# A change to a kernel

A Trainium2 kernel in raw Bass for eight cores. Each change is traced through the code before it is run; then its result is given, and at the end why.

## The inputs

From the reference program:

~~~python
D_MODEL = 2048
BATCH = 8
SEQ = 2048
DEPTH = 2
HEAD_DIM = 128
MIX_HEADS = D_MODEL // HEAD_DIM
MLA_HEADS = MIX_HEADS // 2
NSA_HEADS = MIX_HEADS // 4
MOBA_HEADS = MIX_HEADS - MLA_HEADS - NSA_HEADS
MIX_WIDTH = (MLA_HEADS + NSA_HEADS + MOBA_HEADS) * HEAD_DIM
ROPE_THETA = 500000.0
PARTIAL_ROT = HEAD_DIM // 4
QBLK = 128
MLA_Q_RANK = 512
MLA_KV_RANK = 512
MLA_NOPE = 128
MLA_ROPE = 64
MLA_V = HEAD_DIM
NSA_CMP_LEN = 32
NSA_CMP_STRIDE = 16
NSA_CMP_HIDDEN = HEAD_DIM
NSA_SEL_LEN = 64
NSA_SEL_TOPK = 16
NSA_WINDOW = 512
NSA_FORCE_SCORE = 1.0e4
MOBA_BLOCK = 256
MOBA_TOPK = 3
MOBA_QCHUNK = 64
MEM_LEN = 256
MEM_HEADS = 4
D_FF = 4 * D_MODEL
DEEPNORM_ALPHA = (2 * DEPTH) ** 0.25
DEEPNORM_BETA = (8 * DEPTH) ** -0.25
IN_WIDTH = sum(IN_SPLITS)
kernel_name = 'hybrid_mla_nsa_moba_deepnorm'
def setup_inputs(seed: int = 0) -> dict:
    key = jax.random.key(seed)
    ks = jax.random.split(key, 24)
    L, D = DEPTH, D_MODEL
    f32 = jnp.float32
    def w(k, shape, fan_in, scale=1.0):
        return jax.random.normal(k, shape, f32) * (scale * fan_in ** -0.5)
    def gain(k, shape):
        return 1.0 + 0.02 * jax.random.normal(k, shape, f32)
    def bias(k, shape):
        return 0.02 * jax.random.normal(k, shape, f32)
    return {
        'x': jax.random.normal(ks[0], (BATCH, SEQ, D), f32),
        'mem': jax.random.normal(ks[1], (BATCH, MEM_LEN, D), f32),
        'ln_in_g': gain(ks[2], (D,)),
        'ln_in_b': bias(ks[3], (D,)),
        'w_in': w(ks[4], (L, D, IN_WIDTH), D),
        'mla_q_norm': gain(ks[5], (L, MLA_Q_RANK)),
        'mla_kv_norm': gain(ks[6], (L, MLA_KV_RANK)),
        'mla_w_uq': w(ks[7], (L, MLA_Q_RANK, MLA_HEADS * (MLA_NOPE + MLA_ROPE)), MLA_Q_RANK),
        'mla_w_ukv': w(ks[8], (L, MLA_KV_RANK, MLA_HEADS * (MLA_NOPE + MLA_V)), MLA_KV_RANK),
        'nsa_cmp_w1': w(ks[9], (L, 2, NSA_CMP_LEN * HEAD_DIM, NSA_CMP_HIDDEN), NSA_CMP_LEN * HEAD_DIM),
        'nsa_cmp_w2': w(ks[10], (L, 2, NSA_CMP_HIDDEN, HEAD_DIM), NSA_CMP_HIDDEN),
        'nsa_cmp_pos': 0.1 * jax.random.normal(ks[11], (L, 2, NSA_CMP_LEN, HEAD_DIM), f32),
        'w_out': w(ks[12], (L, MIX_WIDTH, D), MIX_WIDTH, DEEPNORM_BETA),
        'ln1_g': gain(ks[13], (L, D)),
        'ln1_b': bias(ks[14], (L, D)),
        'mem_wq': w(ks[15], (L, D, D), D),
        'mem_wkv': w(ks[16], (L, D, 2 * D), D),
        'mem_wo': w(ks[17], (L, D, D), D, DEEPNORM_BETA),
        'ln2_g': gain(ks[18], (L, D)),
        'ln2_b': bias(ks[19], (L, D)),
        'mlp_w1': w(ks[20], (L, D, D_FF), D),
        'mlp_w2': w(ks[21], (L, D_FF, D), D_FF, DEEPNORM_BETA),
        'ln3_g': gain(ks[22], (L, D)),
        'ln3_b': bias(ks[23], (L, D)),
    }
~~~

## The kernel

This version passes the check below. Parts that the changes do not touch are left out, as marked.

~~~python
import ml_dtypes
import numpy as np
import concourse.bass as bass
import concourse.mybir as mybir
from concourse.bass_utils import run_bass_kernel_spmd
F32 = mybir.dt.float32
BF16 = mybir.dt.bfloat16
AF = mybir.ActivationFunctionType
ALU = mybir.AluOpType
AX = mybir.AxisListType
D = 2048
S_ = 2048
NT = 16
DEPTH = 2
INW = 3916
DFF = 8192
ALPHA = (2 * DEPTH) ** 0.25
NEG = -30000.0
def _rope_tab(dim):
# ... lines 20 to 26 left out
    P = np.zeros((dim, dim), np.float32)
# ... lines 28 to 101 left out
class Own:
    def __init__(self, sem):
        self.sem = sem
        self.n = 0
    def mark(self, ins):
        self.n += 1
        ins.then_inc(self.sem, 1)
class Arena:
    def __init__(self, nc, phase, base):
        self.nc, self.phase, self.at = nc, phase, base
# ... lines 112 to 120 left out
SLABS = [(0, 512), (512, 512), (1088, 512), (1600, 512), (2112, 268), (2380, 512), (2892, 512), (3404, 512)]
JOBS = (
# ... lines 123 to 146 left out
        for n, (kt, lo, hi) in enumerate(tiles):
# ... lines 148 to 156 left out
def make_plans():
    plans = {}
    count = dict(no=0, item=0, misc=0, out=0)
    def add(plan, kind, h, c):
# ... lines 161 to 245 left out
def build_program():
    nc = bass.Bass("TRN2", target_bir_lowering=False)
    pe, act, dve, pool, sp = nc.tensor, nc.scalar, nc.vector, nc.gpsimd, nc.sync
# ... lines 249 to 259 left out
    PT = dscr("PT", [25 * 128, S_], BF16)
# ... lines 261 to 264 left out
    ps = [nc.alloc_psum_tensor(f"ps{i}", [128, 512], F32) for i in range(8)]
    pst = [b[:, :].bitcast(BF16) for b in ps]
    def sem(name):
        return nc.alloc_semaphore(name)
    def sems(name, n):
        return [nc.alloc_semaphore(f"{name}{i}") for i in range(n)]
    phase_bar = sem("phase_bar")
    const_ld = sem("const_ld")
    gb_ld = sem("gb_ld")
# ... lines 274 to 280 stand in the diff
    x0_ld = sem("x0_ld")
    slab_ld = sems("slab_ld", 2)
# ... lines 283 to 287 left out
    pt_st = sems("pt_st", 2)
    vt_st = sems("vt_st", 2)
    ng_st = sem("ng_st")
    at_sc, at_exp, at_pv, at_fin = sem("at_sc"), sem("at_exp"), sem("at_pv"), sem("at_fin")
# ... lines 292 to 299 stand in the diff
    wb_ld = sems("wb_ld", 4)
    pl_mm, pl_res = sem("pl_mm"), sem("pl_res")
# ... lines 302 to 308 stand in the diff
    m1_mm, m1_max, m1_sq, m2_mm, m2_add = sem("m1_mm"), sem("m1_max"), sem("m1_sq"), sem("m2_mm"), sem("m2_add")
    y8_ld, y8_st, h8_st = sems("y8_ld", 8), sems("y8_st", 8), sem("h8_st")
    dve_own = Own(sem("dve_own"))
    act_own = Own(sem("act_own"))
    def dma(e, s, out, in_):
        e.dma_start(out=out, in_=in_).then_inc(s, 16)
# ... lines 315 to 318 left out
    ident = glob.t("ident", [128, 128], BF16)
    tri = glob.t("tri", [128, 128], BF16)
    anti = glob.t("anti", [128, 128], BF16)
    acc0 = glob.t("acc0", [128, 512], F32)
    small = glob.t("small", [128, 64], F32)
    XT = glob.t("XT", [128, 2, 16, 1024], BF16)
    def xt(kt, a, b):
        return XT[:, a // 1024, kt, a % 1024:(b - 1) % 1024 + 1]
    def xts(k0, k1, a, b):
        return XT[:, a // 1024, k0:k1, a % 1024:(b - 1) % 1024 + 1]
    X0 = glob.at - 65536
# ... lines 330 to 340 stand in the diff
              junk=at("li_junk", 64, [128, D], BF16), hb=[at(f"li_hb{i}", 68 + 4 * i, [128, D], BF16) for i in range(2)])
    MT = dict(mf=at("mt_mf", 24.5, [128, 2, D], F32), mb=at("mt_mb", 40.5, [128, 2, D], BF16), mT=at("mt_mT", 48.5, [128, 16, 256], BF16))
    U0 = 88.5
    ML = dict(kr=at("ml_kr", 0, [128, S_], BF16), cqT=at("ml_cqT", 24.5, [128, 4, S_], BF16), ckT=at("ml_ckT", 40.5, [128, 4, S_], BF16),
# ... lines 345 to 347 left out
    A = Arena(nc, "ml", B2 + int(U0 * 1024))
# ... lines 349 to 354 left out
    A = Arena(nc, "pj", B2 + int(U0 * 1024))
# ... lines 356 to 362 left out
    A = Arena(nc, "pjv", cn_at)
# ... lines 364 to 368 left out
    NS = dict(w1=[at(f"ns_w1{i}", 24.5 + 8 * i, [128, 32, 128], BF16) for i in range(2)],
              src=[at(f"ns_src{i}", k, [128, S_], BF16) for i, k in enumerate((40.5, 44.5, 64.5, 68.5))],
# ... lines 371 to 379 left out
    A = Arena(nc, "ns", B2 + 126 * 1024)
    NS.update(ng=A.t("ng", [128, 16, 12], F32), imp=A.t("imp", [128, 8, 32], F32), biasT=[A.t(f"biasT{i}", [128, 512], BF16) for i in range(2)],
              kcT=A.t("kcT", [128, 128], BF16), vcaug=A.t("vcaug", [128, 161], BF16), hid=[A.t(f"hid{i}", [128, 128], BF16) for i in range(2)],
              posT=A.t("posT", [128, 64], BF16), sc=A.t("sc", [128, 4, 32], F32), scb=A.t("scb", [128, 4, 32], F32),
              m8=A.t("mx", [128, 4, 16], F32), bb=[A.t(f"bb{i}", [128, 4, 32], BF16) for i in range(2)])
    assert A.at <= B2 + int(132.75 * 1024)
    MO = dict(qT=at("mo_qT", 0, [128, 4, S_], BF16), kT=at("mo_kT", 16, [128, 4, S_], BF16), va=at("mo_va", 32, [128, 16, 4, 129], BF16),
              biasT=at("mo_biasT", 100.75, [128, 4, S_], BF16), ex2=at("mo_ex2", 138.75, [128, 1024], BF16))
    A = Arena(nc, "mo", B2 + int(80.75 * 1024))
    MO.update(tab=A.t("tab", [128, 16, 3, 8], F32), gm=A.t("gm", [128, 16, 8], F32), s01=A.t("s01", [128, 16, 8], F32),
              m8=A.t("mx", [128, 16, 8], F32), bb=A.t("bb", [128, 16, 8], BF16))
# ... lines 391 to 407 stand in the diff
        return acc0[:, 2 * g:2 * g + 1], acc0[:, 2 * g + 1:2 * g + 2]
    def rms_col(l, j, t):
        i = 224 + (l * 2 + j) * 16 + t
# ... lines 411 to 418 stand in the diff
        act.wait_ge(act_own.sem, act_own.n)
        act.activation(junk, src, AF.Square, accum_out=s2).then_inc(ln_stat, 1)
    def ln_act_sd(L, t):
        act.wait_ge(ln_var, 16 * L + t + 1)
        act.activation(sm(3 + 4 * (t % 2)), sm(2 + 4 * (t % 2)), AF.Sqrt).then_inc(ln_sd, 1)
    def ln_act_cast(L, t, hb, y):
        act.wait_ge(ln_y, 16 * L + t + 1)
        if t >= 2:
# ... lines 427 to 436 stand in the diff
        dve_own.mark(dve.tensor_tensor(msq, mean, mean, ALU.mult))
        dve.wait_ge(dve_own.sem, dve_own.n)
# ... lines 439 to 471 stand in the diff
    def act_ln_in():
        act.wait_ge(acc_zero, 1)
        for t in range(NT):
            act.wait_ge(x_ld[t % 4], 16 * (t // 4 + 1))
            ln_act_stats(0, t, LI["hin"][t % 4][:, :], LI["junk"][:, :])
# ... lines 477 to 480 left out
    def dve_ln_in():
        dve.memset(acc0[:, :], 0.0).then_inc(acc_zero, 1)
        dve.wait_ge(gb_ld, 32)
        for t in range(NT):
            if t >= 2:
                dve.wait_ge(y_st[t % 2], 16 * (t // 2))
                dve.wait_ge(ln_hb, t - 1)
# ... lines 488 to 491 left out
    def sp_gb(L, B):
        g, b = (W["ln_in_g"], W["ln_in_b"]) if L == 0 else (
            (W[f"ln{(L - 1) % 3 + 1}_g"][(L - 1) // 3], W[f"ln{(L - 1) % 3 + 1}_b"][(L - 1) // 3]))
# ... lines 495 to 501 stand in the diff
            dma(sp, x_ld[t], LI["hin"][t][:], x_d[t * 128:(t + 1) * 128, :])
        dma(sp, const_ld, ident[:], C["ident"])
        dma(sp, const_ld, tri[:], C["tri"])
        dma(sp, const_ld, anti[:], C["anti"])
        sp_gb(0, LI)
        for t in range(NT):
            sp.wait_ge(ln_y, t + 1)
# ... lines 509 to 511 left out
        for s in range(2):
            sp.wait_ge(y_st[s], 128)
    def pe_memT():
        pe.wait_ge(mem_bf, 1)
        for i in range(4):
            mt, g2 = i // 2, i % 2
# ... lines 518 to 523 left out
    def act_memT():
        act.wait_ge(mem_ld, 16)
        act.activation(MT["mb"][:], MT["mf"][:], AF.Copy).then_inc(mem_bf, 1)
    def dve_memT():
        for i in range(4):
            mt, g2 = i // 2, i % 2
            dve.wait_ge(mem_tp, i + 1)
            dve.tensor_copy(MT["mT"][:, g2 * 8:(g2 + 1) * 8, mt * 128:(mt + 1) * 128],
                            pst[6 + g2][:, 0:1024].rearrange("p (j q) -> p j q", j=8)).then_inc(mem_cp, 1)
# ... lines 533 to 538 left out
    for j, (kind, slab, c0, n, dest, rope) in enumerate(JOBS):
# ... lines 540 to 579 left out
    def pe_proj(l):
# ... lines 581 to 596 left out
        for g, (j, b) in enumerate(groups):
            kind, slab, c0, n, dest, rope = JOBS[j]
# ... lines 599 to 636 left out
    def act_proj(l):
        for g, (j, b) in enumerate(groups):
            kind, slab, c0, n, dest, rope = JOBS[j]
# ... lines 640 to 663 left out
    def dve_proj(l):
# ... lines 665 to 685 left out
        def rms_cst(g):
# ... lines 687 to 689 left out
            to = ML["ckT" if JOBS[j][4] else "cqT"]
            dve.tensor_copy(to[:, :, b * 128:(b + 1) * 128],
                            pst[6 + n % 2][:, 0:512].rearrange("p (j q) -> p j q", j=4)).then_inc(pj_cst, 1)
        for g, (j, b) in enumerate(groups):
# ... lines 694 to 698 left out
            elif kind == "rms":
# ... lines 700 to 702 left out
                ss, sd = rms_col(l, j, b), sm(8 + 2 * (n % 2))
# ... lines 704 to 718 left out
    def pool_slab(l, s):
        c0, n = SLABS[s]
# ... lines 721 to 723 left out
    def pool_proj(l):
# ... lines 725 to 732 left out
        for to, of in ((128, 32), (160, 0), (192, 32), (224, 0)):
# ... lines 734 to 736 left out
        for g, (j, b) in enumerate(groups):
            kind, slab, c0, n, dest, rope = JOBS[j]
# ... lines 739 to 767 left out
        for j, (kind, slab, c0, n, dest, rope) in enumerate(JOBS):
# ... lines 769 to 794 left out
        i, kt, lo, hi = row
# ... lines 796 to 807 left out
        i, kt, lo, hi = row
# ... lines 809 to 819 left out
    def act_exp(sw, row, pT, scale):
        i, kt, lo, hi = row
# ... lines 822 to 825 left out
        act.activation(pT[i % 4][0:kp, lo * 128:(hi + 1) * 128], ps[i % 3][0:kp, lo * 128:(hi + 1) * 128], AF.Exp,
                       scale=float(scale)).then_inc(at_exp, 1)
# ... lines 828 to 846 left out
        sums = pair_view(u, sw.width)[:, :, 128:129]
# ... lines 848 to 999 left out
    def pe_nsa(l):
# ... lines 1001 to 1065 left out
        for k in range(plan.n_slots):
            if k < n:
# ... lines 1068 to 1070 left out
                ks = slice(row[1] * 128, (row[1] + 1) * 128)
# ... lines 1072 to 1097 left out
    def dve_nsa(l):
        plan = plans["nsa", l]
        acc, imp = NS["acc"], NS["imp"]
        def coef(sw, p, a, gi):
            T = 4 * sw.c + 2 * p
            dve_own.mark(dve.tensor_tensor(cols(a + 2), cols(a), NS["ng"][:, T:T + 2, 3 * sw.h + gi:3 * sw.h + gi + 1], ALU.mult))
            dve.wait_ge(dve_own.sem, dve_own.n)
        def cmp_fin(sw, p):
# ... lines 1106 to 1108 left out
            for j in range(2):
                T = 4 * c + 2 * p + j
# ... lines 1111 to 1122 left out
        def branch_fin(sw, p):
# ... lines 1124 to 1126 left out
            for j in range(2):
                T = 4 * c + 2 * p + j
# ... lines 1129 to 1131 left out
                else:
                    to = acc[:, (T + 8) % 16, h, :] if sw.kind == "win" else NS["onb"][sw.out % 2][:, 2 * p + j, :]
# ... lines 1134 to 1243 left out
        for i in range(2):
            dve.wait_ge(cm_act, 2 * l + i + 1)
            dve.tensor_tensor(NS["hid"][i][:, 0:127], NS["ug"][i][:, 0:127], NS["xg"][i][:, 0:127], ALU.mult).then_inc(cm_hid, 1)
# ... lines 1247 to 1255 left out
    def pool_nsa(l):
# ... lines 1257 to 1259 left out
        ins.then_inc(nb_zero, 1)
        pool.wait_ge(ms_fill, plan.cmp2_last + 1)
        pool.memset(MO["va"][:, :, :, 128:129], 1.0).then_inc(va_ones, 1)
        pool.wait_ge(at_fin, 2 * plan.sel_no[1, 3] + 2)
        pool.memset(MO["biasT"][:, :, :], 0.0).then_inc(mb_zero, 1)
    def sp_nsa(l):
# ... lines 1266 to 1275 left out
        sp.wait_ge(va_ones, l + 1)
# ... lines 1277 to 1312 left out
            for ev in plan.hooks.get(k, ()):
                dve_out(ev[1], 12 + ev[2].h, ev[2].c)
# ... lines 1315 to 1344 stand in the diff
            if t >= 2:
                dve.wait_ge(y_st[t % 2], 16 * (yst_before[L] + t // 2))
# ... lines 1347 to 1353 stand in the diff
        dve.wait_ge(gb_ld, 32 * (L + 1))
        for t in range(NT):
            if t + 1 < NT:
                add(t + 1)
            y = B["y"][t % 2]
            ln_dve(L, t, y[:, :], y[:, :], B["gB"][:, :], B["bB"][:, :])
# ... lines 1360 to 1404 stand in the diff
                dt, half = v // 2, v % 2
                if v == 0:
                    pe.wait_ge(xw_ld[h % 2], 64 * (2 * l + h // 2 + 1))
                if 8 * h + v >= 2:
                    pe.wait_ge(xt_cp, n - 1)
                for j in range(8):
                    ins = pe.transpose(pst[6 + n % 2][:, j * 128:(j + 1) * 128], XA["wq"][h % 2][dt][:, 8 * half + j, :], ident[:, :])
                ins.then_inc(xt_tp, 1)
            if h == 0:
                pe.wait_ge(kx_ld, 16 * (l + 1))
            pe.wait_ge(xt_cp, 32 * l + 8 * h + 8)
            for p in range(8):
# ... lines 1417 to 1419 left out
                for j in range(2):
                    kt = 2 * p + j
                    for dt in range(4):
                        ins = pe.matmul(ps[w % 4][:, j * 256:(j + 1) * 256], XA["wqT"][h % 2][:, dt, kt * 128:(kt + 1) * 128], kx[:, 4 * h + dt, :],
# ... lines 1424 to 1485 stand in the diff
            dve.wait_ge(xt_tp, n + 1)
# ... lines 1487 to 1528 stand in the diff
    def mlp_slab(l, s):
        b, q, j = s // 32, s // 8 % 4, s % 8
        if s >= 3:
            r = s - 3
            base = 256 * l + 32 * (r // 8)
            if r % 8 < 4:
                pool.wait_ge(m1_mm, base + 8 * (r % 8) + 8)
            else:
                pool.wait_ge(m2_mm, base + 8 * (r % 8 - 4) + 8)
        if j < 4:
            c0 = (4 * q + j) * 512
            of = W["mlp_w1"][l, :, c0:c0 + 512].rearrange("(kt p) n -> p kt n", p=128)
        else:
            of = W["mlp_w2"][l, q * 2048:(q + 1) * 2048, (j - 4) * 512:(j - 3) * 512].rearrange("(ft p) n -> p ft n", p=128)
        dma(pool, mw_ld[s % 3], MP["ring"][s % 3][:], of)
# ... lines 1544 to 1546 left out
    def pe_mlp(l, last):
        L = 3 + 3 * l
        for b in range(2):
            for q in range(4):
# ... lines 1551 to 1570 left out
                for c4 in range(4):
                    s = 8 * (4 * b + q) + 4 + c4
                    pe.wait_ge(*mlp_ready(l, s))
                    for tt in range(8):
                        if c4:
                            pe.wait_ge(m2_add, base + 8 * (c4 - 1) + tt + 1)
                        elif tt < 4:
                            pe.wait_ge(m1_max, base + 27 + tt)
                        elif tt == 4:
# ... lines 1580 to 1586 stand in the diff
                            if c4 == 0 and tt == 0:
                                pe.wait_ge(m1_sq, base + 2 * f + 1)
                            if c4 == 0 and tt == 4 and f == 0:
                                pe.wait_ge(m1_sq, base + 32)
                            ins = pe.matmul(ps[(tt + 2) % 8][:, :], MP["HT"][:, f, tt * 128:(tt + 1) * 128], MP["ring"][s % 3][:, f, :],
# ... lines 1592 to 1597 left out
    def act_mlp(l, last):
        L = 3 + 3 * l
# ... lines 1600 to 1602 left out
        def cast(t):
            act.wait_ge(ln_y, 16 * L + t + 1)
            if t:
                act.wait_ge(ln_tp, 2 * (tp_before[L] + t))
            act.activation(MP["hb"][:, :], MP["y8"][:, t % 8, :], AF.Copy).then_inc(ln_hb, 1)
        for b in range(2):
            for q in range(4):
                base = 256 * l + 32 * (4 * b + q)
                for f in range(16):
                    for th in range(2):
# ... lines 1613 to 1616 left out
                        act.activation(MP["rrs"][:, n % 4 * 512:(n % 4 + 1) * 512], ps[(2 * f + th) % 6][:, :], AF.Relu).then_inc(m1_max, 1)
# ... lines 1618 to 1623 left out
        junk = MP["rrs"][:, :]
# ... lines 1625 to 1633 left out
    def dve_mlp(l, last):
        L = 3 + 3 * l
        y8 = MP["y8"]
        def norm(t):
            ln_dve(L, t, y8[:, t % 8, :], y8[:, t % 8, :], MP["gB"][:, :], MP["bB"][:, :])
        dve.wait_ge(gb_ld, 32 * (L + 1))
        for b in range(2):
            for q in range(4):
                base = 256 * l + 32 * (4 * b + q)
                for f in range(16):
                    for th in range(2):
# ... lines 1645 to 1647 left out
                        dve.tensor_tensor(MP["HT"][:, f, th * 512:(th + 1) * 512], rr, rr, ALU.mult).then_inc(m1_sq, 1)
# ... lines 1649 to 1656 left out
                for c4 in range(4):
                    for tt in range(8):
                        dve.wait_ge(m2_mm, base + 8 * c4 + tt + 1)
# ... lines 1660 to 1668 left out
        for t in range(8, 17):
            if t < 16:
                norm(t)
# ... lines 1672 to 1678 stand in the diff
        y8 = MP["y8"]
        def load_y(b, j):
            t = 8 * b + j
            dma(sp, y8_ld[j], y8[:, j, :], h_from[t * 128:(t + 1) * 128, :])
# ... lines 1683 to 1687 left out
        for j in range(9):
            if j < 8:
                sp.wait_ge(ln_y, 16 * L + j + 1)
                dma(sp, y8_st[j], h_to[j * 128:(j + 1) * 128, :], y8[:, j, :])
            if j:
                sp.wait_ge(y8_st[j - 1], 16 * (2 * l + 1))
                if not last:
# ... lines 1695 to 1701 stand in the diff
            sp.wait_ge(h8_st, 128)
            dma(sp, x0_ld, XT[:, 0, :, :], hT_to[:, 0:1024].rearrange("(kt p) q -> p kt q", p=128))
        for j in range(8):
            sp.wait_ge(ln_y, 16 * L + 8 + j + 1)
# ... lines 1706 to 1840 left out
~~~

## The check

Each version is built for the chip and then run in the instruction-level simulator with its race detector on. The run must end, and the outputs must be finite and agree with the reference within bounds. A version can fail by a data race, a semaphore race, a deadlock, NaN or inf, wrong values, a read of memory that it has not written, or a refusal by the build. The simulator fills memory that was never written with NaN and refuses most reads of bytes that still belong to an earlier tile.

## Change 1, to the kernel above

~~~diff
--- before.py
+++ after.py
@@ -274,7 +274,7 @@
     hin_ld = sems("hin_ld", 2)
     x_ld = sems("x_ld", 4)
     ln_stat, ln_var, ln_sd, ln_y, ln_hb = sem("ln_stat"), sem("ln_var"), sem("ln_sd"), sem("ln_y"), sem("ln_hb")
-    ln_tp, ln_ht = sem("ln_tp"), sem("ln_ht")
+    ln_tp, ln_h0, ln_h1 = sem("ln_tp"), sem("ln_h0"), sem("ln_h1")
     y_st = sems("y_st", 2)
     ht_st = sem("ht_st")
     mem_ld, mem_bf, mem_tp, mem_cp, mem_st = sem("mem_ld"), sem("mem_bf"), sem("mem_tp"), sem("mem_cp"), sem("mem_st")
@@ -292,8 +292,8 @@
     ms_fill, ms_done = sem("ms_fill"), sem("ms_done")
     tabq_ld, ns_ld, nsw_ld, nst_ld, mo_ld, mt_ld = (sem("tabq_ld"), sem("ns_ld"), sem("nsw_ld"), sem("nst_ld"), sem("mo_ld"),
                                                     sem("mt_ld"))
-    vh_ones, vsw_ones, va_ones, nb_zero, mb_zero, x_ones = (sem("vh_ones"), sem("vsw_ones"), sem("va_ones"), sem("nb_zero"),
-                                                            sem("mb_zero"), sem("x_ones"))
+    vh_ones, vsw_ones, va_ones, nb_zero, mb_zero = (sem("vh_ones"), sem("vsw_ones"), sem("va_ones"), sem("nb_zero"),
+                                                            sem("mb_zero"))
     acc_zero = sem("acc_zero")
     cm_dve, cm_act, cm_hid, tk_bias = sem("cm_dve"), sem("cm_act"), sem("cm_hid"), sem("tk_bias")
     gt_km, gt_bb = sem("gt_km"), sem("gt_bb")
@@ -302,7 +302,9 @@
     memT_ld, kx_ld, vx_ld = sem("memT_ld"), sem("kx_ld"), sem("vx_ld")
     kvw_ld, kv_st, xw_ld, wo_ld = sems("kvw_ld", 3), sems("kv_st", 2), sems("xw_ld", 2), sems("wo_ld", 4)
     xt_tp, xt_cp, xa_mm, xa_cp = sem("xt_tp"), sem("xt_cp"), sem("xa_mm"), sem("xa_cp")
-    xs_mm, xs_exp, xo_mm, xr_done, xp_norm = sem("xs_mm"), sem("xs_exp"), sem("xo_mm"), sem("xr_done"), sem("xp_norm")
+    xs_mm, xs_max, xs_exp, xp_norm, xp_tp, xp_cp = sem("xs_mm"), sem("xs_max"), sem("xs_exp"), sem("xp_norm"), sem("xp_tp"), sem("xp_cp")
+    xc_mm, xc_res = sem("xc_mm"), sem("xc_res")
+    xh_ld, xh_st = sems("xh_ld", 4), sems("xh_st", 4)
     xb_mm, xb_act, xb_dve = sem("xb_mm"), sem("xb_act"), sem("xb_dve")
     mw_ld = sems("mw_ld", 3)
     hb_ld = sem("hb_ld")
@@ -330,11 +332,6 @@
     B2 = glob.at
     def at(name, kib, shape, dt):
         return Arena(nc, "b", B2 + int(kib * 1024)).t(name, shape, dt)
-    def ln_bufs(p, k0, k1):
-        return dict(gB=at(f"{p}_gB", k0, [128, D], F32), bB=at(f"{p}_bB", k0 + 8, [128, D], F32),
-                    hin=[at(f"{p}_hin{i}", k0 + 16 + 8 * i, [128, D], F32) for i in range(2)],
-                    y=[at(f"{p}_y{i}", k0 + 32 + 8 * i, [128, D], F32) for i in range(2)],
-                    junk=at(f"{p}_junk", k1, [128, D], BF16), hb=[at(f"{p}_hb{i}", k1 + 4 + 4 * i, [128, D], BF16) for i in range(2)])
     LI = dict(gB=at("li_gB", 0, [128, D], F32), bB=at("li_bB", 8, [128, D], F32),
               hin=[at(f"li_hin{i}", 16 + 8 * i, [128, D], F32) for i in range(4)],
               y=[at(f"li_y{i}", 48 + 8 * i, [128, D], F32) for i in range(2)],
@@ -391,17 +388,22 @@
     for k, dt in (("km", F32), ("kmh", BF16), ("kml", BF16), ("kmd", F32)):
         MO[k] = [A.t(f"{k}{i}", [128, 8], dt) for i in range(2)]
     assert A.at <= B2 + int(84.75 * 1024)
-    PL = dict(Wb=[at(f"pl_Wb{i}", k, [128, 16, 512], BF16) for i, k in enumerate((48.5, 64.5, 84.75, 116.75))], **ln_bufs("pl", 0, 100.75))
+    PL = dict(Wb=[at(f"pl_Wb{i}", k, [128, 16, 512], BF16) for i, k in enumerate((48.5, 64.5, 84.75, 116.75))],
+              gB=at("pl_gB", 0, [128, D], F32), bB=at("pl_bB", 8, [128, D], F32),
+              hin=[at(f"pl_hin{i}", 16 + 8 * i, [128, D], F32) for i in range(2)],
+              y=[at(f"pl_y{i}", 32 + 8 * i, [128, D], F32) for i in range(2)],
+              hb=[at(f"pl_hb{i}", 100.75 + 4 * i, [128, D], BF16) for i in range(2)])
     XA = dict(wq=[[at(f"xa_wq{i}{j}", k, [128, 16, 128], BF16) for j, k in enumerate(ks)]
-                  for i, ks in enumerate(((80.5, 112.75, 132.75, 136.75), (64, 68, 72, 76)))],
-              wqT=[at(f"xa_wqT{i}", 16 * i, [128, 4, D], BF16) for i in range(2)], A=at("xa_A", 32, [128, 16, 1024], BF16),
-              kx=at("xa_kx", 84.75, [128, 16, 256], BF16), P=at("xa_P", 0, [128, 8, S_], BF16),
-              wo=[at(f"xa_wo{i}", 64 + 16 * i, [128, 4, D], BF16) for i in range(4)], vx=at("xa_vx", 128, [128, 16, 256], BF16),
-              rec=[at(f"xa_rec{i}", 136 + 2 * i, [128, 512], F32) for i in range(2)], ones=at("xa_ones", 140, [128, 128], BF16),
-              B=at("xa_B", 32, [128, 8, D], BF16))
-    PW = ln_bufs("xa_pw", 64, 112)
+                  for i, ks in enumerate(((108.75, 112.75, 132.75, 136.75), (48, 52, 56, 60)))],
+              wqT=[at(f"xa_wqT{i}", 16 * i, [128, 4, D], BF16) for i in range(2)], A=at("xa_A", 64, [128, 16, 1024], BF16),
+              kx=at("xa_kx", 32, [128, 16, 256], BF16), vx=at("xa_vx", 128, [128, 16, 256], BF16),
+              wo=[at(f"xa_wo{i}", k, [128, 4, D], BF16) for i, k in enumerate((96, 112, 48, 96))],
+              B=at("xa_B", 0, [128, 8, D], BF16), PT=[at(f"xa_PT{i}", 32 + 2 * i, [128, 8, 128], BF16) for i in range(8)],
+              pq=[at(f"xa_pq{i}", 136 + 2 * i, [128, 1024], BF16) for i in range(2)])
+    PW = dict(b=[at(f"xa_pw_b{i}", k, [128, D], F32) for i, k in enumerate((48, 56, 96, 104))], gB=at("xa_pw_gB", 112, [128, D], F32),
+              bB=at("xa_pw_bB", 120, [128, D], F32), hb=[at(f"xa_pw_hb{i}", 128 + 4 * i, [128, D], BF16) for i in range(2)])
     MP = dict(hT=XT[:, 0, :, :], HT=Arena(nc, "mp", X0 + 32768).t("HT", [128, 16, 1024], BF16),
-              y8=at("mp_y8", 0, [128, 8, D], F32), ring=[at(f"mp_w{i}", k, [128, 16, 512], BF16) for i, k in enumerate((124.5, 64, 80))],
+              y8=at("mp_y8", 0, [128, 8, D], F32), ring=[at(f"mp_w{i}", k, [128, 16, 512], BF16) for i, k in enumerate((64, 80, 124.5))],
               rrs=at("mp_rr", 96, [128, 2048], BF16), gB=at("mp_gB", 100, [128, D], F32), bB=at("mp_bB", 108, [128, D], F32),
               hb=at("mp_hb", 116, [128, D], BF16), hTt=at("mp_hTt", 120, [128, 16, 128], BF16))
     def ln_cols(g):
@@ -411,8 +413,8 @@
         return acc0[:, i:i + 1]
     def sm(i):
         return small[:, i:i + 1]
-    hin_before = {1: 0, 2: 8, 4: 16, 5: 24}
-    yst_before = {0: 0, 1: 8, 2: 16, 4: 24, 5: 32}
+    hin_before = {1: 0, 4: 8}
+    yst_before = {0: 0, 1: 8, 4: 16}
     def ln_act_stats(L, t, src, junk):
         s1, s2 = ln_cols(16 * L + t)
         act_own.mark(act.activation(junk, src, AF.Copy, accum_out=s1))
@@ -427,10 +429,10 @@
             act.wait_ge(ln_tp, 2 * (tp_before[L] + t - 1))
         act.activation(hb, y, AF.Copy).then_inc(ln_hb, 1)
     tp_before = {0: 0, 1: 16, 2: 32, 3: 48, 4: 64, 5: 80}
-    def ln_dve(L, t, src, y, gB, bB):
+    def ln_dve_var(L, t):
         s1, s2 = ln_cols(16 * L + t)
         o = 4 * (t % 2)
-        mean, msq, var, sd = sm(o), sm(o + 1), sm(o + 2), sm(o + 3)
+        mean, msq, var = sm(o), sm(o + 1), sm(o + 2)
         dve.wait_ge(ln_stat, 16 * L + t + 1)
         dve_own.mark(dve.tensor_scalar(mean, s1, 1.0 / D, None, op0=ALU.mult))
         dve.wait_ge(dve_own.sem, dve_own.n)
@@ -439,33 +441,39 @@
         dve_own.mark(dve.scalar_tensor_tensor(out=var, in0=s2, scalar=1.0 / D, in1=msq, op0=ALU.mult, op1=ALU.subtract))
         dve.wait_ge(dve_own.sem, dve_own.n)
         dve.tensor_scalar(var, var, 1e-5, None, op0=ALU.add).then_inc(ln_var, 1)
+    def ln_dve_norm(L, t, src, y, gB, bB):
+        o = 4 * (t % 2)
+        mean, sd = sm(o), sm(o + 3)
         dve.wait_ge(ln_sd, 16 * L + t + 1)
         dve_own.mark(dve.reciprocal(sd, sd))
         dve_own.mark(dve.scalar_tensor_tensor(out=y, in0=src, scalar=mean, in1=gB, op0=ALU.subtract, op1=ALU.mult))
         dve.wait_ge(dve_own.sem, dve_own.n)
         dve.scalar_tensor_tensor(out=y, in0=y, scalar=sd, in1=bB, op0=ALU.mult, op1=ALU.add).then_inc(ln_y, 1)
+    def ln_dve(L, t, src, y, gB, bB):
+        ln_dve_var(L, t)
+        ln_dve_norm(L, t, src, y, gB, bB)
     def ln_pe_tp(L, t, hb):
         n = tp_before[L] + t
         pe.wait_ge(ln_hb, n + 1)
         for g2 in range(2):
             if n:
-                pe.wait_ge(ln_ht, 2 * (n - 1) + g2 + 1)
+                pe.wait_ge((ln_h0, ln_h1)[g2], n)
             for j in range(8):
                 kt = g2 * 8 + j
                 ins = pe.transpose(pst[6 + g2][:, j * 128:(j + 1) * 128], hb[:, kt * 128:(kt + 1) * 128], ident[:, :])
             ins.then_inc(ln_tp, 1)
+    def ln_ht(e, L, t, g2, to):
+        n = tp_before[L] + t
+        e.wait_ge(ln_tp, 2 * n + g2 + 1)
+        src = pst[6 + g2][:, 0:1024].rearrange("p (j q) -> p j q", j=8)
+        ins = e.activation(to, src, AF.Copy) if e is act else e.tensor_copy(to, src)
+        ins.then_inc((ln_h0, ln_h1)[g2], 1)
     def ln_dve_ht(L, t, tile):
-        n = tp_before[L] + t
         for g2 in range(2):
-            dve.wait_ge(ln_tp, 2 * n + g2 + 1)
-            dve.tensor_copy(xts(g2 * 8, (g2 + 1) * 8, tile * 128, tile * 128 + 128),
-                            pst[6 + g2][:, 0:1024].rearrange("p (j q) -> p j q", j=8)).then_inc(ln_ht, 1)
+            ln_ht(dve, L, t, g2, xts(g2 * 8, (g2 + 1) * 8, tile * 128, tile * 128 + 128))
     def ln_dve_tile(L, t, to):
-        n = tp_before[L] + t
         for g2 in range(2):
-            dve.wait_ge(ln_tp, 2 * n + g2 + 1)
-            dve.tensor_copy(to[:, g2 * 8:(g2 + 1) * 8, :],
-                            pst[6 + g2][:, 0:1024].rearrange("p (j q) -> p j q", j=8)).then_inc(ln_ht, 1)
+            ln_ht(dve, L, t, g2, to[:, g2 * 8:(g2 + 1) * 8, :])
     def pe_ln_in():
         for t in range(NT):
             ln_pe_tp(0, t, LI["hb"][t % 2])
@@ -495,7 +503,8 @@
         dma(sp, gb_ld, B["gB"][:], g.partition_broadcast(128))
         dma(sp, gb_ld, B["bB"][:], b.partition_broadcast(128))
     def sp_ht_store(L, tb, hT_to):
-        sp.wait_ge(ln_ht, 2 * (tp_before[L] + 4 * tb + 4))
+        sp.wait_ge(ln_h0, tp_before[L] + 4 * tb + 4)
+        sp.wait_ge(ln_h1, tp_before[L] + 4 * tb + 4)
         dma(sp, ht_st, hT_to[:, tb * 512:(tb + 1) * 512].rearrange("(kt p) q -> p kt q", p=128), xts(0, 16, tb * 512, tb * 512 + 512))
     def sp_ln_in():
         for t in range(4):
@@ -1315,30 +1324,35 @@
     def pool_mob(l):
         for c4 in range(4):
             dma(pool, wb_ld[c4], PL["Wb"][c4][:], W["w_out"][l, :, c4 * 512:(c4 + 1) * 512].rearrange("(kt p) n -> p kt n", p=128))
-    def pe_ln_tiles(m, L, B, nk, lhs, rhs):
+    def pe_pl(l):
+        L = 1 + 3 * l
         for t in range(NT):
             for c4 in range(4):
-                if t == 0 and m % 2 == 0:
-                    pe.wait_ge(wb_ld[c4], 16 * (m // 2 + 1))
+                if t == 0:
+                    pe.wait_ge(wb_ld[c4], 16 * (l + 1))
                 n = 4 * t + c4
                 if n >= 6:
-                    pe.wait_ge(pl_res, 64 * m + n - 5)
-                for kt in range(nk):
-                    ins = pe.matmul(ps[n % 6][:, :], lhs(kt, t), rhs(kt, c4), start=kt == 0, stop=kt == nk - 1)
+                    pe.wait_ge(pl_res, 64 * l + n - 5)
+                for kt in range(16):
+                    ins = pe.matmul(ps[n % 6][:, :], xt(kt, t * 128, t * 128 + 128), PL["Wb"][c4][:, kt, :], start=kt == 0, stop=kt == 15)
                 ins.then_inc(pl_mm, 1)
             if t >= 2:
-                ln_pe_tp(L, t - 2, B["hb"][t % 2])
-        ln_pe_tp(L, 14, B["hb"][0])
-        ln_pe_tp(L, 15, B["hb"][1])
-    def act_ln_tiles(m, L, B):
+                ln_pe_tp(L, t - 2, PL["hb"][t % 2])
+        ln_pe_tp(L, 14, PL["hb"][0])
+        ln_pe_tp(L, 15, PL["hb"][1])
+    def act_pl(l):
+        L = 1 + 3 * l
         for t in range(NT):
-            act.wait_ge(pl_res, 64 * m + 4 * t + 4)
-            ln_act_stats(L, t, B["y"][t % 2][:, :], B["junk"][:, :])
+            act.wait_ge(pl_res, 64 * l + 4 * t + 4)
+            if t >= 2:
+                act.wait_ge(ln_tp, 2 * (tp_before[L] + t - 1))
+            ln_act_stats(L, t, PL["y"][t % 2][:, :], PL["hb"][t % 2][:, :])
             if t >= 1:
-                ln_act_cast(L, t - 1, B["hb"][(t - 1) % 2][:, :], B["y"][(t - 1) % 2][:, :])
+                ln_act_cast(L, t - 1, PL["hb"][(t - 1) % 2][:, :], PL["y"][(t - 1) % 2][:, :])
             ln_act_sd(L, t)
-        ln_act_cast(L, 15, B["hb"][1][:, :], B["y"][1][:, :])
-    def dve_ln_tiles(m, L, B):
+        ln_act_cast(L, 15, PL["hb"][1][:, :], PL["y"][1][:, :])
+    def dve_pl(l):
+        L, B = 1 + 3 * l, PL
         def add(t):
             y, hin = B["y"][t % 2], B["hin"][t % 2]
             dve.wait_ge(hin_ld[t % 2], 16 * (hin_before[L] + t // 2 + 1))
@@ -1347,7 +1361,7 @@
                 dve.wait_ge(ln_hb, tp_before[L] + t - 1)
             for c4 in range(4):
                 n = 4 * t + c4
-                dve.wait_ge(pl_mm, 64 * m + n + 1)
+                dve.wait_ge(pl_mm, 64 * l + n + 1)
                 dve.scalar_tensor_tensor(out=y[:, c4 * 512:(c4 + 1) * 512], in0=hin[:, c4 * 512:(c4 + 1) * 512], scalar=float(ALPHA),
                                          in1=ps[n % 6][:, :], op0=ALU.mult, op1=ALU.add).then_inc(pl_res, 1)
         add(0)
@@ -1360,45 +1374,39 @@
             if t >= 1:
                 ln_dve_ht(L, t - 1, t - 1)
         ln_dve_ht(L, 15, 15)
-    def sp_ln_loop(m, L, B, h_from, h_to, hT_to):
+    def sp_pl(l, h_from, h_to):
+        L = 1 + 3 * l
         def load(t):
-            dma(sp, hin_ld[t % 2], B["hin"][t % 2][:], h_from[t * 128:(t + 1) * 128, :])
+            dma(sp, hin_ld[t % 2], PL["hin"][t % 2][:], h_from[t * 128:(t + 1) * 128, :])
+        load(0)
+        load(1)
+        sp_gb(L, PL)
         for t in range(NT):
-            sp.wait_ge(pl_res, 64 * m + 4 * t + 4)
+            sp.wait_ge(pl_res, 64 * l + 4 * t + 4)
             if t + 2 < NT:
                 load(t + 2)
             if t >= 1:
                 sp.wait_ge(ln_y, 16 * L + t)
-                dma(sp, y_st[(t - 1) % 2], h_to[(t - 1) * 128:t * 128, :], B["y"][(t - 1) % 2][:])
-            if hT_to is not None and t == 14:
-                sp_ht_store(L, 2, hT_to)
+                dma(sp, y_st[(t - 1) % 2], h_to[(t - 1) * 128:t * 128, :], PL["y"][(t - 1) % 2][:])
         sp.wait_ge(ln_y, 16 * L + 16)
-        dma(sp, y_st[1], h_to[1920:2048, :], B["y"][1][:])
+        dma(sp, y_st[1], h_to[1920:2048, :], PL["y"][1][:])
         for s in range(2):
             sp.wait_ge(y_st[s], 16 * (yst_before[L] + 8))
-        if hT_to is not None:
-            sp_ht_store(L, 3, hT_to)
-            sp.wait_ge(ht_st, 32 * (m // 2 + 1))
-    def pe_pl(l):
-        pe_ln_tiles(2 * l, 1 + 3 * l, PL, 16, lambda kt, t: xt(kt, t * 128, t * 128 + 128), lambda kt, c4: PL["Wb"][c4][:, kt, :])
-    def act_pl(l):
-        act_ln_tiles(2 * l, 1 + 3 * l, PL)
-    def dve_pl(l):
-        dve_ln_tiles(2 * l, 1 + 3 * l, PL)
     def xa_wq(l, h):
         for dt in range(4):
             c0 = h * 512 + dt * 128
             dma(pool, xw_ld[h % 2], XA["wq"][h % 2][dt][:], W["mem_wq"][l, :, c0:c0 + 128].rearrange("(kt p) n -> p kt n", p=128))
     def pool_pl(l):
         xa_wq(l, 0)
-    def sp_pl(l, h_from, h_to):
-        L = 1 + 3 * l
-        dma(sp, hin_ld[0], PL["hin"][0][:], h_from[0:128, :])
-        dma(sp, hin_ld[1], PL["hin"][1][:], h_from[128:256, :])
-        sp_gb(L, PL)
-        sp_ln_loop(2 * l, L, PL, h_from, h_to, None)
+    XD = 8
+    def xa_sum(l, t, h):
+        i = 288 + 64 * l + 4 * t + h
+        return acc0[:, i:i + 1]
+    def xa_group(g):
+        return g // 4, g % 4
     def pe_xa(l):
-        P, A, B, kx, vx = XA["P"], XA["A"], XA["B"], XA["kx"], XA["vx"]
+        A, B, PT_, kx, vx = XA["A"], XA["B"], XA["PT"], XA["kx"], XA["vx"]
+        L = 2 + 3 * l
         for h in range(4):
             for v in range(8):
                 n = 32 * l + 8 * h + v
@@ -1424,62 +1432,103 @@
                                         start=j == 0 and dt == 0, stop=j == 1 and dt == 3)
                 ins.then_inc(xa_mm, 1)
         pe.wait_ge(xa_cp, 32 * (l + 1))
-        pe.wait_ge(x_ones, l + 1)
-        def sums(i):
-            pe.wait_ge(xs_exp, 32 * l + 2 * i + 2)
-            if i >= 2:
-                pe.wait_ge(xr_done, 16 * l + i - 1)
-            c, h = i // 4, i % 4
-            for mt in range(2):
-                ins = pe.matmul(ps[4 + i % 2][:, :], XA["ones"][:, :], P[:, 2 * h + mt, c * 512:(c + 1) * 512], start=mt == 0, stop=mt == 1)
-            ins.then_inc(xo_mm, 1)
-        for i in range(16):
-            c, h = i // 4, i % 4
-            for mt in range(2):
-                n = 2 * i + mt
-                if n >= 4:
-                    pe.wait_ge(xs_exp, 32 * l + n - 3)
+        pe.wait_ge(xt_cp, 32 * (l + 1))
+        def scores(t):
+            for hp in range(2):
+                n = 32 * l + 2 * t + hp
+                if t:
+                    pe.wait_ge(xs_exp, n - 1)
                 for kt in range(16):
-                    c0 = h * 256 + mt * 128
-                    ins = pe.matmul(ps[n % 4][:, :], A[:, kt, c0:c0 + 128], xt(kt, c * 512, c * 512 + 512), start=kt == 0, stop=kt == 15)
+                    ins = pe.matmul(ps[4 + hp][:, :], xt(kt, t * 128, t * 128 + 128), A[:, kt, hp * 512:(hp + 1) * 512], start=kt == 0, stop=kt == 15)
                 ins.then_inc(xs_mm, 1)
-            if i >= 1:
-                sums(i - 1)
-        sums(15)
-        pe.wait_ge(vx_ld, 16 * (l + 1))
-        pe.wait_ge(xs_exp, 32 * (l + 1))
-        for g in range(32):
-            h, mt, n4 = g // 8, g // 4 % 2, g % 4
-            if g % 8 == 0:
-                pe.wait_ge(wo_ld[h], 16 * (l + 1))
-            if g >= 4:
-                pe.wait_ge(xb_dve if g % 2 else xb_act, 16 * l + (g - 4) // 2 + 1)
-            for dt in range(4):
-                ins = pe.matmul(ps[g % 4][:, :], vx[:, 4 * h + dt, mt * 128:(mt + 1) * 128], XA["wo"][h][:, dt, n4 * 512:(n4 + 1) * 512],
-                                start=dt == 0, stop=dt == 3)
-            ins.then_inc(xb_mm, 1)
-        pe.wait_ge(xb_act, 16 * (l + 1))
-        pe.wait_ge(xb_dve, 16 * (l + 1))
-        pe.wait_ge(xp_norm, 32 * (l + 1))
-        pe_ln_tiles(2 * l + 1, 2 + 3 * l, PW, 8, lambda kt, t: P[:, kt, t * 128:(t + 1) * 128], lambda kt, c4: B[:, kt, c4 * 512:(c4 + 1) * 512])
+        def weights(t):
+            pe.wait_ge(xp_norm, 16 * l + t + 1)
+            if t:
+                pe.wait_ge(xp_cp, 16 * l + t)
+            if t - XD + 1 >= 3:
+                pe.wait_ge(ln_h0, tp_before[L] + t - XD - 1)
+            for j in range(8):
+                ins = pe.transpose(pst[6][:, j * 128:(j + 1) * 128], XA["pq"][t % 2][:, j * 128:(j + 1) * 128], ident[:, :])
+            ins.then_inc(xp_tp, 1)
+        def b_groups():
+            pe.wait_ge(vx_ld, 16 * (l + 1))
+            for g in range(32):
+                k, n4 = xa_group(g)
+                h, mt = k // 2, k % 2
+                if g % 8 == 0:
+                    pe.wait_ge(wo_ld[h], 16 * (l + 1))
+                if g >= 4:
+                    pe.wait_ge(xb_dve if g % 2 else xb_act, 16 * l + (g - 4) // 2 + 1)
+                for dt in range(4):
+                    ins = pe.matmul(ps[g % 4][:, :], vx[:, 4 * h + dt, mt * 128:(mt + 1) * 128], XA["wo"][h][:, dt, n4 * 512:(n4 + 1) * 512],
+                                    start=dt == 0, stop=dt == 3)
+                ins.then_inc(xb_mm, 1)
+            pe.wait_ge(xb_act, 16 * (l + 1))
+            pe.wait_ge(xb_dve, 16 * (l + 1))
+        for t in range(-XD, NT + 3):
+            if t == 0:
+                b_groups()
+            if 0 <= t < NT:
+                pe.wait_ge(xp_cp, 16 * l + t + 1)
+                for c4 in range(4):
+                    n = 64 * l + 4 * t + c4
+                    if t:
+                        pe.wait_ge(xc_res, n - 3)
+                    for kt in range(8):
+                        ins = pe.matmul(ps[c4][:, :], PT_[t % XD][:, kt, :], B[:, kt, c4 * 512:(c4 + 1) * 512], start=kt == 0, stop=kt == 7)
+                    ins.then_inc(xc_mm, 1)
+            if t >= 3:
+                pe.wait_ge(xp_cp, 16 * l + min(t + XD - 1, NT))
+                ln_pe_tp(L, t - 3, PW["hb"][(t - 3) % 2])
+            if t + XD < NT:
+                scores(t + XD)
+            if 0 <= t + XD - 1 < NT:
+                weights(t + XD - 1)
     def act_xa(l):
-        P, A, B = XA["P"], XA["A"], XA["B"]
+        A, B = XA["A"], XA["B"]
+        L = 2 + 3 * l
         for w in range(32):
             h, p = w // 8, w % 8
             act.wait_ge(xa_mm, 32 * l + w + 1)
             act.activation(A[:, 2 * p:2 * p + 2, h * 256:(h + 1) * 256], ps[w % 4][:, :].rearrange("p (j m) -> p j m", j=2), AF.Copy).then_inc(xa_cp, 1)
-        for n in range(32):
-            i, mt = n // 2, n % 2
-            c, h = i // 4, i % 4
-            act.wait_ge(xs_mm, 32 * l + n + 1)
-            act.activation(P[:, 2 * h + mt, c * 512:(c + 1) * 512], ps[n % 4][:, :], AF.Exp, scale=float(512.0 ** -0.5)).then_inc(xs_exp, 1)
-        for g in range(0, 32, 2):
-            h, mt, n4 = g // 8, g // 4 % 2, g % 4
-            act.wait_ge(xb_mm, 32 * l + g + 1)
-            act.activation(B[:, 2 * h + mt, n4 * 512:(n4 + 1) * 512], ps[g % 4][:, :], AF.Copy).then_inc(xb_act, 1)
-        act_ln_tiles(2 * l + 1, 2 + 3 * l, PW)
+        def exps(t):
+            for hp in range(2):
+                act.wait_ge(xs_max, 32 * l + 2 * t + hp + 1)
+                if t >= 2:
+                    act.wait_ge(xp_tp, 16 * l + t - 1)
+                for j in range(2):
+                    h = 2 * hp + j
+                    ins = act.activation(XA["pq"][t % 2][:, h * 256:(h + 1) * 256], ps[4 + hp][:, j * 256:(j + 1) * 256], AF.Exp,
+                                         bias=sm(48 + 4 * (t % 2) + h), scale=float(512.0 ** -0.5), accum_out=xa_sum(l, t, h))
+                ins.then_inc(xs_exp, 1)
+        for t in range(-XD, NT + 3):
+            if 0 <= t + XD - 1 < NT:
+                exps(t + XD - 1)
+            if t == 0:
+                for g in range(0, 32, 2):
+                    k, n4 = xa_group(g)
+                    act.wait_ge(xb_mm, 32 * l + g + 1)
+                    act.activation(B[:, k, n4 * 512:(n4 + 1) * 512], ps[g % 4][:, :], AF.Copy).then_inc(xb_act, 1)
+            if 0 <= t + XD - 2 < NT:
+                u = t + XD - 2
+                act.wait_ge(xp_tp, 16 * l + u + 1)
+                if u >= XD:
+                    act.wait_ge(xc_mm, 64 * l + 4 * (u - XD) + 4)
+                act.activation(XA["PT"][u % XD][:, :, :], pst[6][:, 0:1024].rearrange("p (j q) -> p j q", j=8), AF.Copy).then_inc(xp_cp, 1)
+            if 1 <= t < NT + 1:
+                ln_act_sd(L, t - 1)
+            if 2 <= t < NT + 2:
+                ln_act_cast(L, t - 2, PW["hb"][t % 2][:, :], PW["b"][(t - 2) % 4][:, :])
+            if 0 <= t < NT:
+                act.wait_ge(xc_res, 64 * l + 4 * t + 4)
+                if t >= 3:
+                    act.wait_ge(ln_tp, 2 * (tp_before[L] + t - 2))
+                ln_act_stats(L, t, PW["b"][t % 4][:, :], PW["hb"][(t + 1) % 2][:, :])
+            if t >= 3:
+                ln_ht(act, L, t - 3, 1, xts(8, 16, (t - 3) * 128, (t - 2) * 128))
     def dve_xa(l):
-        P, B = XA["P"], XA["B"]
+        B = XA["B"]
+        L = 2 + 3 * l
         for v in range(32):
             n = 32 * l + v
             h, dt, half = v // 8, v // 2 % 4, v % 2
@@ -1487,42 +1536,92 @@
             if h >= 2 and v % 8 == 0:
                 dve.wait_ge(xa_mm, 32 * l + 8 * (h - 1))
             dve.tensor_copy(XA["wqT"][h % 2][:, dt, half * 1024:(half + 1) * 1024], pst[6 + n % 2][:, 0:1024]).then_inc(xt_cp, 1)
-        for i in range(16):
-            c, h = i // 4, i % 4
-            rec = XA["rec"][i % 2]
-            dve.wait_ge(xo_mm, 16 * l + i + 1)
-            dve.reciprocal(rec[:, :], ps[4 + i % 2][:, :]).then_inc(xr_done, 1)
-            dve.wait_ge(xr_done, 16 * l + i + 1)
-            for mt in range(2):
-                w = P[:, 2 * h + mt, c * 512:(c + 1) * 512]
-                dve.tensor_tensor(w, w, rec[:, :], ALU.mult).then_inc(xp_norm, 1)
-        for g in range(1, 32, 2):
-            h, mt, n4 = g // 8, g // 4 % 2, g % 4
-            dve.wait_ge(xb_mm, 32 * l + g + 1)
-            dve.tensor_copy(B[:, 2 * h + mt, n4 * 512:(n4 + 1) * 512], ps[g % 4][:, :]).then_inc(xb_dve, 1)
-        dve_ln_tiles(2 * l + 1, 2 + 3 * l, PW)
+        def maxima(t):
+            for hp in range(2):
+                a = 48 + 4 * (t % 2) + 2 * hp
+                dve.wait_ge(xs_mm, 32 * l + 2 * t + hp + 1)
+                dve_own.mark(dve.tensor_reduce(out=small[:, a:a + 2], in_=ps[4 + hp][:, :].rearrange("p (h m) -> p h m", h=2), axis=AX.X, op=ALU.max))
+                dve.wait_ge(dve_own.sem, dve_own.n)
+                dve.tensor_scalar(small[:, a:a + 2], small[:, a:a + 2], -float(512.0 ** -0.5), None, op0=ALU.mult).then_inc(xs_max, 1)
+        def normed(t):
+            a = 56 + 4 * (t % 2)
+            i = 288 + 64 * l + 4 * t
+            dve.wait_ge(xs_exp, 32 * l + 2 * t + 2)
+            dve_own.mark(dve.reciprocal(small[:, a:a + 4], acc0[:, i:i + 4]))
+            dve.wait_ge(dve_own.sem, dve_own.n)
+            for h in range(4):
+                w = XA["pq"][t % 2][:, h * 256:(h + 1) * 256]
+                ins = dve.tensor_scalar(w, w, sm(a + h), None, op0=ALU.mult)
+            ins.then_inc(xp_norm, 1)
+        for t in range(-XD, NT + 3):
+            if t == 0:
+                for g in range(1, 32, 2):
+                    k, n4 = xa_group(g)
+                    dve.wait_ge(xb_mm, 32 * l + g + 1)
+                    dve.tensor_copy(B[:, k, n4 * 512:(n4 + 1) * 512], ps[g % 4][:, :]).then_inc(xb_dve, 1)
+                dve.wait_ge(gb_ld, 32 * (L + 1))
+            if 1 <= t < NT + 1:
+                ln_dve_var(L, t - 1)
+            if 0 <= t < NT:
+                b = PW["b"][t % 4]
+                dve.wait_ge(xh_ld[t % 4], 16 * (4 * l + t // 4 + 1))
+                for c4 in range(4):
+                    dve.wait_ge(xc_mm, 64 * l + 4 * t + c4 + 1)
+                    dve.scalar_tensor_tensor(out=b[:, c4 * 512:(c4 + 1) * 512], in0=b[:, c4 * 512:(c4 + 1) * 512], scalar=float(ALPHA),
+                                             in1=ps[c4][:, :], op0=ALU.mult, op1=ALU.add).then_inc(xc_res, 1)
+            if t >= 3:
+                ln_ht(dve, L, t - 3, 0, xts(0, 8, (t - 3) * 128, (t - 2) * 128))
+            if 0 <= t + XD - 1 < NT:
+                normed(t + XD - 1)
+            if 1 <= t < NT + 1:
+                b = PW["b"][(t - 1) % 4][:, :]
+                ln_dve_norm(L, t - 1, b, b, PW["gB"][:, :], PW["bB"][:, :])
+            if t + XD < NT:
+                maxima(t + XD)
     def pool_xa(l):
         xa_wq(l, 1)
         for h in (2, 3):
             pool.wait_ge(xt_tp, 32 * l + 8 * (h - 1))
             xa_wq(l, h)
-        pool.wait_ge(xa_mm, 32 * (l + 1))
-        pool.memset(XA["ones"][:, :], 1.0).then_inc(x_ones, 1)
-        for h in range(4):
+        def wo(h):
             dma(pool, wo_ld[h], XA["wo"][h][:], W["mem_wo"][l, h * 512:(h + 1) * 512, :].rearrange("(dt p) n -> p dt n", p=128))
-        pool.wait_ge(xb_mm, 32 * (l + 1))
+        pool.wait_ge(xt_tp, 32 * l + 24)
+        wo(0)
+        wo(1)
+        pool.wait_ge(xt_tp, 32 * (l + 1))
+        wo(2)
+        pool.wait_ge(xb_mm, 32 * l + 8)
+        wo(3)
+        pool.wait_ge(xs_mm, 32 * (l + 1))
         mlp_slab(l, 0)
+        mlp_slab(l, 1)
     def sp_xa(l, h_from, h_to, hT_to):
         L = 2 + 3 * l
         dma(sp, kx_ld, XA["kx"][:], KVT[0:2048, :].rearrange("(d p) m -> p d m", p=128))
-        sp.wait_ge(xa_mm, 32 * (l + 1))
+        sp.wait_ge(xt_tp, 32 * l + 24)
         dma(sp, vx_ld, XA["vx"][:], KVT[2048:4096, :].rearrange("(d p) m -> p d m", p=128))
-        sp.wait_ge(xb_mm, 32 * l + 8)
+        def load(t):
+            dma(sp, xh_ld[t % 4], PW["b"][t % 4][:], h_from[t * 128:(t + 1) * 128, :])
+        sp.wait_ge(xb_mm, 32 * l + 16)
         sp_gb(L, PW)
-        sp.wait_ge(xb_mm, 32 * l + 16)
-        dma(sp, hin_ld[0], PW["hin"][0][:], h_from[0:128, :])
-        dma(sp, hin_ld[1], PW["hin"][1][:], h_from[128:256, :])
-        sp_ln_loop(2 * l + 1, L, PW, h_from, h_to, hT_to)
+        sp.wait_ge(xb_mm, 32 * l + 24)
+        load(0)
+        load(1)
+        sp.wait_ge(xb_mm, 32 * l + 32)
+        load(2)
+        load(3)
+        for t in range(NT):
+            sp.wait_ge(ln_y, 16 * L + t + 1)
+            dma(sp, xh_st[t % 4], h_to[t * 128:(t + 1) * 128, :], PW["b"][t % 4][:])
+            if 1 <= t < NT - 3:
+                sp.wait_ge(xh_st[(t - 1) % 4], 16 * (4 * l + (t - 1) // 4 + 1))
+                load(t + 3)
+            if t == 14:
+                sp_ht_store(L, 2, hT_to)
+        for s in range(4):
+            sp.wait_ge(xh_st[s], 64 * (l + 1))
+        sp_ht_store(L, 3, hT_to)
+        sp.wait_ge(ht_st, 32 * (l + 1))
     SLOTS = [22, 21, 21]
     def mlp_ready(l, s):
         return mw_ld[s % 3], 16 * (SLOTS[s % 3] * l + s // 3 + 1)
@@ -1580,7 +1679,8 @@
                             if b or q:
                                 pe.wait_ge(m2_add, base)
                             if b and q == 0 and not last:
-                                pe.wait_ge(ln_ht, 2 * (tp_before[L] + 8))
+                                pe.wait_ge(ln_h0, tp_before[L] + 8)
+                                pe.wait_ge(ln_h1, tp_before[L] + 8)
                         elif tt >= 6:
                             pe.wait_ge(m1_max, base + 25 + tt)
                         for f in range(16):
@@ -1672,7 +1772,7 @@
             if t > 8 and not last:
                 ln_dve_ht(L, t - 1, t - 1)
     def pool_mlp(l):
-        for s in range(1, 64):
+        for s in range(2, 64):
             mlp_slab(l, s)
     def sp_mlp(l, last, h_from, h_to, hT_from, hT_to):
         L = 3 + 3 * l
@@ -1695,7 +1795,8 @@
                     sp.wait_ge(ln_hb, tp_before[L] + j)
                 load_y(1, j - 1)
                 if not last:
-                    sp.wait_ge(ln_ht, 2 * (tp_before[L] + j))
+                    sp.wait_ge(ln_h0, tp_before[L] + j)
+                    sp.wait_ge(ln_h1, tp_before[L] + j)
                     dma(sp, h8_st, hT_to[:, (j - 1) * 128:j * 128].rearrange("(kt p) q -> p kt q", p=128), MP["hTt"][:])
         if not last:
             sp.wait_ge(m1_mm, 256 * (l + 1))
~~~

### Trace

1. Hunks, in order.
- Semaphores: `ln_ht` splits into `ln_h0`, `ln_h1`; `x_ones` goes; `xs_max`, `xp_tp`, `xp_cp`, `xc_mm`, `xc_res`, `xh_ld[4]`, `xh_st[4]` come.
- `ln_bufs` goes; PL has no junk and its hb sits at 100.75 and 104.75.
- XA map: wqT and B at 0..32, kx at 32..40, PT at 32..48, A at 64..96, wo at 96, 112, 48, 96, vx at 128..136, pq at 136..140.
- PW: b at 48, 56, 96, 104; gB 112, bB 120, hb 128 and 132. MLP ring order is now 64, 80, 124.5.
- `ln_dve` splits into var and norm; `ln_ht` becomes a helper for ACT or DVE.
- pl functions are specialised; stats junk goes into hb.
- xa is rewritten: scores per token tile in banks 4 and 5, weight transposes in bank 6, projection in banks 0..3, LN transposes in banks 6 and 7.
- mlp: two slabs are preloaded, and waits use both ht semaphores.

2. Does pl's junk in `hb[t % 2]` hit a live hb? Before stats(t), ACT waits `ln_tp` for 2*(tp_before+t-1), so tile t-2 is transposed. For t=2 that is tile 0, whose transposes follow PE's matmuls of t=2; those need only `pl_res` up to 6 tile parts. The cast of t-2 comes at ACT's trip t-1. Neither a cycle nor an overlap arises. The cast of t over the junk follows `ln_act_sd`, whose `ln_var` wait is behind `ln_stat`.

3. Loads in xa. vx covers wq[0][2] and waits `xt_tp` 24, when h=2 is transposed. wo(0), wo(1) wait for the same count over 108.75..116.75. wo(2) at 48..64 covers wq[1] and waits 32. wo(3) over wo(0) waits `xb_mm` 8; groups 0..7 are h=0. gB and bB over wo(1) wait 16, b[0] and b[1] over wo(2) wait 24, b[2] and b[3] over wo(3) wait 32. Each matches the last reader. ring[0] and ring[1] at 64..96 cover A, and `xs_mm` 32(l+1) is A's last read.

4. Banks 4 and 5. scores(t) waits `xs_exp` n-1 = 32l+2(t-1)+hp+1, so exps of t-1 on that bank are over, and with them the DVE maximum, since exps wait on `xs_max`. ACT and DVE therefore never read the bank together. `in_` is [128,2,256] and the output is two columns, which is legal for a PSUM read. The columns 288+64l+4t+h end at 415 of 512, past the RMS columns that end at 287; acc0 was zeroed. The bias is -scale*max, so the softmax is right.

5. Bank 6 has two users. At trip t PE runs ln_pe_tp(t-3) after waiting `xp_cp` for min(t+7,16); weights(t+6) was issued a trip earlier, whose copy is count t+7. weights(u) waits `ln_h0` for tp_before+u-9; the last LN transpose was tile u-10, count u-9. Both agree. For u=10 the trip is 3, the tile 0, the count 1.

6. pq and PT. exps(t) waits `xp_tp` t-1, so transposes of t-2 are done. PT[u%8] waits `xc_mm` for tile u-8. PT over kx is written only after PE has passed all of `xa_mm`. B over wqT likewise.

7. Cycles? Trip -8: scores(0), maxima(0). Trip -7: exps(0), normed(0), scores(1), weights(0). Trip -1: scores(7) needs exps(6), which needs weights(4), from trip -3. Trip 0: exps(7) needs maxima(7), done in trip -1; then the B copies on both engines; xc(0) needs `xp_cp` 1, met. Trip 5: ACT stats(5) waits for the transposes of tile 2, which PE issues in trip 5 after xc(5), needing the cast of tile 2 from ACT's trip 4. Trip 18: PE does tile 15, cast in trip 17. No cycle shows.

8. hb in PW. stats(t) writes `hb[(t + 1) % 2]`, the buffer of tile t-3, after `ln_tp` 2*(tp_before+t-2): tile t-3 is transposed. The cast of t-1 reuses that buffer at trip t+1, after `ln_act_sd(L, t)`, which is behind `ln_stat` of t. Sound.

9. PW b has four slots, used in place: load, residual add, norm, store, cast. Who frees a slot for the next load? SP at its trip t does `sp.wait_ge(ln_y, 16 * L + t + 1)`, stores t, waits `xh_st[(t - 1) % 4]`, then `load(t + 3)`. Slot (t+3)%4 is that of tile t-1. Its readers after the norm are the store of t-1, which is awaited, and ACT's `ln_act_cast(L, t - 2, ..., PW["b"][(t - 2) % 4])`, which handles tile t-1 at ACT's trip t+1. Does `ln_y` of tile t imply that cast?

10. With t=1: load(4) writes b[0]; the cast of tile 0 reads b[0] at ACT trip 2. In ACT trip 2 the order is exps(9), PT(8), `ln_act_sd(L, 1)`, and only then cast(0). `ln_y` of tile 1 needs `ln_sd` of tile 1, incremented before the cast. Other waits of DVE before norm(1): `xc_mm` of tile 2, `xs_exp` of tile 9, `xh_ld`, `ln_stat` 1. PE before xc(2) has waited `xp_cp` 3 and `xc_res` of tile 1. None is incremented at or after cast(0).

11. A middle trip, t=6: load(9) into b[1], cast(5) in ACT trip 7. DVE in trip 7 also waits `ln_tp` of tile 4, for which PE waited `ln_hb` of tile 4, one tile short of 5; `xp_cp` 14 is PT(13), before sd(6). The last load, t=12: load(15) into b[3], cast(11) in ACT trip 13; `ln_hb` reaches DVE only for tile 10. The gap is the same on each trip. The sp_mlp code has `sp.wait_ge(ln_hb, tp_before[L] + j)` before its reload, while sp_xa has no wait on `ln_hb` at all.

12. Does time hide it? norm(1) is two 2048-wide fp32 DVE passes and the store follows, so cast(0) probably finishes first and values may stay right; yet nothing orders the DMA write with the ACT read. The Trainium skill's overview says engines synchronise only through semaphores, and an ordering detector sees a write and a read of b[0] with no chain between them.

13. Remaining places. SP at t=14 waits for 12 tiles on both ht semaphores with all loads already issued, so no hang. mlp waits on `ln_h0` and `ln_h1` at tp_before+8 equal the old 2*(...). Slabs start at 2 in `pool_mlp`, with 0 and 1 issued in xa. Barriers between phases lie in left-out lines.

14. Weighing: buffers, banks and counts close except for the reload of PW b, which lacks an order behind ACT's cast. It is present on every schedule as an unordered pair, first at tile 4 of layer 0, and no earlier fault was found. The forecast is a data race on `xa_pw_b0`.

Verdict before the run: it fails with a data race (chance of passing: 8 in 100).

### Result

The version failed with a data race.

~~~text
RaceCondition: Single-core race (core 0)
WRITE(b_xa_pw_b0_208) without proper synchronization with prior op READ(b_xa_pw_b0_208) which is Activation instruction #1195, but this WRITE is only synchronized with Activation instructions through #1194. The current op is SDMA packets on HWDGE queue of SP (qSPDynamicHW) engines 0,1,2,3,4,5,6,7,8,9,10,11,12,13,14,15 (#208 on engine 0).
Prior Instruction I-52767 : ACT Activation out=[dt.bfloat16@b_xa_pw_hb0_214_set:[[2048, 128], [1, 2048]]] in=[dt.float32@b_xa_pw_b0_208_set:[[2048, 128], [1, 2048]], 0, 1, 0] func=ActivationFunctionType.Copy  update:S[ln_hb]++1
Current Instruction I-70077 :  SP DMACopy out=[dt.float32@b_xa_pw_b0_208_set:[[2048, 128], [1, 2048]]] in=[dt.float32@hres1_set+1048576:[[2048, 128], [1, 2048]]] queue=qSPDynamicHW mode=Copy oob_is_err=True cce_op=AluOpType.bypass single_packet=False ant_dge_precooked=True  update:S[xh_ld0]+=16
~~~

## Trying a fix

Step 9 of the trace asks for this order, and steps 10 and 11 show it missing. ACT #1195, from `b_xa_pw_b0` into `xa_pw_hb0`, is the cast of tile 0. The SDMA write from `hres1` at offset 1048576, which is row 512, is `load(4)`; its chain reaches only ACT #1194. SP needs the cast's `ln_hb` count, `tp_before[L] + t`.

~~~diff
--- before.py
+++ after.py
@@ -1616,4 +1616,5 @@
             if 1 <= t < NT - 3:
                 sp.wait_ge(xh_st[(t - 1) % 4], 16 * (4 * l + (t - 1) // 4 + 1))
+                sp.wait_ge(ln_hb, tp_before[L] + t)
                 load(t + 3)
             if t == 14:
~~~

The cast of tile t-1 brings `ln_hb` to `tp_before[L] + t`, so every reload from `load(4)` to `load(15)` now follows both readers of its slot. ACT casts tile t-1 in trip t+1, while the new load is first needed in DVE's trip t+3, so no cycle closes. Later increments come from ACT behind the counted one. The remaining risk is a fault in a later phase that this race hid. Chance of passing: 82 in 100.

The patched version passed the check.

The run confirms that SP's wait on `ln_hb` closes the race and that no further fault shows in the simulator; the patched version was not run on a chip. The patch cures the fault. It gives up only the overlap of the reload with the cast of tile t-1. SP's next store already waits for `ln_y` of tile t+1, which needs `ln_sd` of that tile, and ACT raises that count in trip t+2, behind the cast of tile t-1. `sp_mlp` already waits on `ln_hb` before its reload, so the printed lines show no other place to mend.

## Why change 1 failed

A reload must be ordered after every reader of its slot, and a semaphore raised just ahead of the last reader in the same queue does not cover that reader. Before the change, `hin` took the loads, and DVE waited on `ln_hb` before it rewrote `y`.

The Trainium skill's architecture overview calls unsynchronised access to one memory a real hazard. A chip could cast new residual rows into hT, though timing may often hide it (not run).

The trace in hindsight. The forecast was right. Step 10 decided it: `ln_y` of tile 1 rests on `ln_sd`, "incremented before the cast", and no other wait of DVE or PE that it lists reaches that cast. Step 11 holds for t=6 and t=12, as does its statement that `sp_xa` has no wait on `ln_hb`. The patched version leaves the buffer map, banks 4 to 6 and the trip order unchanged, so its pass agrees with steps 3 to 8 in the simulator. Step 13 rested on left-out lines for the phase barriers. Step 12's timing estimate was not tested.

To carry over. When a change merges separate input and output buffers into one in-place ring, list every reader of a slot, including a cast on another engine, and check that the reload's waits cover the last one; a semaphore raised just before that reader in the same queue does not.
